# A change to a kernel

A Trainium2 kernel in raw Bass. Each change is traced through the code before it is run; then its result is given, and at the end why.

## The inputs

From the reference program:

~~~python
D_MODEL = 1024
BATCH = 1
SEQ = 512
DEPTH = 1
MEM_LEN = 256
POOL_WINDOWS = (2, 4, 8, 16)
POOL_GROUPS = 4
POOL_GROUP_DIM = D_MODEL // 8
POOL_DIM = POOL_GROUPS * POOL_GROUP_DIM
MLA_HEADS = 8
QK_NOPE_DIM = 128
QK_ROPE_DIM = 64
V_HEAD_DIM = 128
Q_LORA_RANK = 384
KV_LORA_RANK = 256
MLA_V_DIM = MLA_HEADS * V_HEAD_DIM
ROPE_THETA = 10000.0
Q_BLOCK = 128
XATTN_HEADS = 4
XATTN_HEAD_DIM = 128
XATTN_DIM = XATTN_HEADS * XATTN_HEAD_DIM
N_BRANCHES = 3
IN_SPLIT_SIZES = (POOL_DIM, Q_LORA_RANK, KV_LORA_RANK, QK_ROPE_DIM, XATTN_DIM, N_BRANCHES * D_MODEL)
D_IN = sum(IN_SPLIT_SIZES)
N_GROUPS = 4
EXPERTS_PER_GROUP = 8
N_EXPERTS = N_GROUPS * EXPERTS_PER_GROUP
TOP_K = 2
D_EXPERT = D_MODEL // 4
MOE_BLOCK = 128
RMS_EPS = 1e-6
NEG_INF = -1e30
DEPTH_2 = 2
HEAD_DIM = 64
A_Q_HEADS = 8
A_KV_HEADS = 2
WINDOW = 128
B_HEADS = 8
WIN_ROWS = 8
WIN_COLS = 16
QCOLS = 16
KCOLS = QCOLS + WIN_COLS
C_Q_HEADS = 8
C_KV_HEADS = 2
A_Q = A_Q_HEADS * HEAD_DIM
BRANCH_WIDTH = A_Q
def setup_inputs(seed=0):
    out = dict(first_inputs(seed))
    for name, value in second_inputs(seed + 1).items():
        if name != "x":
            out[name + "_2"] = value
    return out
def setup_inputs(seed=0):
    import zlib
    import numpy as np
    out = dict(_drawn_inputs(seed))
    spreads = {}
    factors = {'gate_b': 3.481,
     'q_norm_g': 3.494,
     'mem_norm_g': 3.924,
     'b_router_group': 5.914,
     'b_router_expert': 4.364,
     'ffn1_norm_2': 4.73,
     'mix_norm_2': 8.0,
     'sink_a_2': 8.0,
     'rpb_b_2': 6.037,
     'qnorm_c_2': 8.0,
     'knorm_c_2': 8.0,
     'ffn2_norm_2': 4.974,
     'final_norm_2': 2.728}
    for name, (base, spread) in spreads.items():
        noise = np.random.default_rng([zlib.crc32(name.encode()), seed]).standard_normal(out[name].shape)
        drawn = base * np.exp(spread * noise) if base else spread * noise
        out[name] = __import__('jax').numpy.asarray(drawn.astype(out[name].dtype))
    for name, factor in factors.items():
        out[name] = (out[name] * factor).astype(out[name].dtype)
    return out
~~~

## The kernel

This version passes the check below. Parts that the changes do not touch are left out, as marked.

~~~python
import math
from contextlib import ExitStack, contextmanager
import numpy as np
import concourse.bass as bass
from concourse import mybir
F32 = mybir.dt.float32
F32R = mybir.dt.float32r
I32 = mybir.dt.int32
ALU = mybir.AluOpType
ACT = mybir.ActivationFunctionType
AX = mybir.AxisListType
P = 128
D = 1024
DC = D // P
SEQ = 512
META = 16
L = SEQ + META
MEM = 256
HALF = L // 2
BANK = 512
# ... lines 21 to 25 left out
PANEL = 8
N_FF = 2816 // P
QUAD = 4
GROUPS = (8, 8, 6)
LAST_UNITS = GROUPS[-1]
PAIRS = N_FF
CHAINED = 1
BLOCK = QUAD * P
ORDER = [k + QUAD * high for k in range(QUAD) for high in range(2)]
EXPERTS = 32
N_GROUPS = 4
PER_GROUP = 8
# ... lines 38 to 56 left out
G1 = {}
# ... lines 58 to 60 left out
    G1[_name] = _at
# ... lines 62 to 69 left out
class Tally:
# ... lines 71 to 74 left out
    def now(self, name):
        value = self.n.get(name, 0)
        for register, per in self.open:
            if per.get(name, 0):
                value = register * per[name] + value
        return value
    def next(self, name, k=1):
        self.n[name] = self.n.get(name, 0) + k
        return self.now(name)
# ... lines 84 to 88 left out
    def acc(self, b=None):
        if b is None:
            b, self.turn = self.turn, (self.turn + 1) % N_ACC
        return b, self.next(("acc", b))
    @contextmanager
    def loop(self, eng, times, first=0, **per):
        per = {(("acc", int(k[3:])) if k.startswith("acc") else k): v for k, v in per.items()}
        assert per["panel"] % 2 == 0, "a loop's body takes panels from both slots alike"
        before = dict(self.n)
# ... lines 98 to 108 left out
def flat(ap):
    return ap.rearrange("p a b -> p (a b)")
def token_tiles(full):
    return [(META + P * i, P) for i in range(SEQ // P)] + [(0, META)] if full else [(P * i, P) for i in range(SEQ // P)]
PANELS_1 = 88
# ... lines 114 to 132 left out
class Step:
    def __init__(self, M, scores, lo, hi, turns, values, scale, mode="plain", table=None, head=None,
                 opens=False, closes=False, to=None, sink=None):
        self.M, self.scores, self.lo, self.hi, self.turns, self.values = M, scores, lo, hi, turns, values
        self.scale, self.mode, self.table, self.head = scale, mode, table, head
        self.opens, self.closes, self.to, self.sink = opens, closes, to, sink
class Product:
# ... lines 140 to 148 stand in the diff
CORNER = {C11: (0, 0, W_BANK, A12), C22: (1, 1, V_BANK, S3), C12: (0, 1, Q_BANK, S4), C21: (1, 0, EDGE, A22)}
class Pair:
    def __init__(self, M, query, keys, n, tiles, out, table=None, sink=None, opens=True, closes=True, to=None, late=False,
# ... lines 152 to 154 left out
        self.table, self.sink, self.opens, self.closes, self.to, self.late = table, sink, opens, closes, to, late
class Shape:
    def __init__(self, wide, slots, stride, tiles, scale):
        self.wide, self.slots, self.stride, self.tiles, self.scale = wide, slots, stride, tiles, scale
# ... lines 159 to 169 left out
def build(nc, mem, x, meta, positions, tables, g1, g2, tab, w8, w6, wp, wexp, y, rows_in, rows_out):
# ... lines 171 to 175 left out
    with ctx:
        X = sb("X", [P, DC, L])
        at = nc.sbuf_base
        h_hi = sb("h_hi", [P, DC, L], F32R)
        e_h_hi = nc.alloc_sbuf_tensor_at("e_h_hi", [P, 2 * W_COLS], F32, offset=at)
        at = nc.sbuf_base
        h_lo = sb("h_lo", [P, DC, L], F32R)
        e_h_lo = nc.alloc_sbuf_tensor_at("e_h_lo", [P, 2 * W_COLS], F32, offset=at)
        at = nc.sbuf_base
        fast_hi = sb("fast_hi", [P, QUAD, 7 * HALF], F32R)
        hid_hi = nc.alloc_sbuf_tensor_at("hid_hi", [P, HID, L], F32R, offset=at)
        e_hid_hi = nc.alloc_sbuf_tensor_at("e_hid_hi", [P, PARTS * W_COLS], F32, offset=at)
        at = nc.sbuf_base
        fast_lo = sb("fast_lo", [P, QUAD, 7 * HALF], F32R)
# ... lines 190 to 192 left out
        raw = sb("raw", [P, 2, PANEL * P])
        at = nc.sbuf_base
        w_hi = sb("w_hi", [P, 2, PANEL * P], F32R)
        e_w_hi = nc.alloc_sbuf_tensor_at("e_w_hi", [P, W_COLS], F32, offset=at)
        at = nc.sbuf_base
        w_lo = sb("w_lo", [P, 2, PANEL * P], F32R)
        e_w_lo = nc.alloc_sbuf_tensor_at("e_w_lo", [P, W_COLS], F32, offset=at)
        qb = sb("qb", [P, 4, L])
        at = nc.sbuf_base
# ... lines 202 to 206 left out
        at = nc.sbuf_base
# ... lines 208 to 211 left out
        at = nc.sbuf_base
# ... lines 213 to 216 left out
        at = nc.sbuf_base
# ... lines 218 to 220 left out
        at = nc.sbuf_base
# ... lines 222 to 228 left out
        p1 = sb("p1", [P, N_G1])
# ... lines 230 to 236 left out
        ps = ctx.enter_context(nc.psum_tensor("ps", [P, 2 * N_ACC, BANK], F32))
# ... lines 238 to 265 left out
        lo_done = sem("lo_done")
        acc_full = [sem(f"acc_full{i}") for i in range(N_ACC)]
        acc_free = [sem(f"acc_free{i}") for i in range(N_ACC)]
# ... lines 269 to 306 left out
        product_done = sem("product_done")
# ... lines 308 to 310 left out
        v_added = sem("v_added")
# ... lines 312 to 314 left out
        norm_full = sem("norm_full")
        root_ready = sem("root_ready")
        v_scaled = sem("v_scaled")
        b_ready = sem("b_ready")
        picked_used = sem("picked_used")
        v_ready = sem("v_ready")
        v_hi = sem("v_hi")
# ... lines 322 to 352 left out
        def acc(b, n):
            return ps[:, 2 * b:2 * b + 2, 0:HALF] if n == L else ps[:, 2 * b, 0:n]
# ... lines 355 to 362 left out
        def grouped_pairs(kind, meta=True):
# ... lines 364 to 366 left out
            for j in range(4):
                for i in range(4):
# ... lines 369 to 377 left out
                    pairs.append(Pair(
# ... lines 379 to 383 left out
                        late=j == 3, turns=turns))
# ... lines 385 to 437 left out
        inverse = kb[:, 0, :]
# ... lines 439 to 474 left out
        def stretch(tile, at, n=E_COLS):
# ... lines 476 to 507 left out
        last_root = merged[:, 4, 0:SEQ]
        joint_sum = e_h_hi[:, 5 * L:5 * L + SEQ]
        joint_gain, joint_weight = s_all[:, 448:448 + DC], sinks[:, 0:DC]
# ... lines 511 to 532 left out
        def v_halves(m, first=False):
            src = e_h_hi if first else flat(merged[:, 1:5, :])
            return src[:, 0:8 * m].rearrange("p (a c) -> p a c", c=m)
        fifth_product = s_all[:, 2 * L + BLOCK:2 * L + BLOCK + HALF]
# ... lines 537 to 548 left out
        def _(pe):
# ... lines 550 to 556 left out
            def take(b=None):
                b, k = T.acc(b)
                pe.wait_ge(acc_free[b], k)
                return b
# ... lines 561 to 609 left out
            def linear(n, acts, ready=None, b=None):
                if ready is None:
                    slot = T.n.get("panel", 0) % 2
# ... lines 613 to 616 left out
                slot = panel()
# ... lines 618 to 744 left out
            def merge(n, o_at, deep, written=None, at=0):
# ... lines 746 to 748 left out
                with T.loop(pe, 2, **(MERGE8 if deep else MERGE4)):
                    for two in range(2):
# ... lines 751 to 755 left out
                        else:
# ... lines 757 to 759 left out
                            slot = panel()
# ... lines 761 to 811 left out
            with T.loop(pe, MLA_PAIRS, **MLA_LOOP):
                slot = panel()
                product(take(), SEQ, [w(slot, k) for k in range(3)], cq)
                slot = panel()
# ... lines 816 to 818 left out
                for one in range(2):
                    slot = panel()
# ... lines 821 to 831 left out
            slot = panel()
# ... lines 833 to 839 left out
            slot = panel()
# ... lines 841 to 985 left out
            for c in range(DC):
# ... lines 987 to 989 left out
                pe.matmul(ps[upper, 2 * b, :], joint_weight[:, c:c + 1].to_broadcast([P, P // 2]), sq[:, META:L],
                          start=c == 0, stop=c == DC - 1)
# ... lines 992 to 998 stand in the diff
                step = number // PAIRS
                for i, one in enumerate(PRODUCTS):
                    if i == A11:
                        if opens:
# ... lines 1003 to 1008 stand in the diff
                        if opens:
                            pe.wait_ge(acc_free[1], T.now(("acc", 1)) + 1)
                        if number:
                            pe.wait_ge(corner_taken, 4 * (number - 1) + C22 + 1)
                    if i == S2:
# ... lines 1014 to 1016 left out
                    if i == A22:
                        pe.wait_ge(v_added, number + 1)
                    if first and i in (A11, S2, A12):
                        pe.wait_ge(b_ready, 3 * QUAD * step + {A11: 10, S2: 11, A12: 12}[i])
# ... lines 1021 to 1030 left out
                    by, count = one.low
                    if by == "pool":
                        pe.wait_ge(pair_lo_pool, 4 * number + count)
                    else:
                        pe.wait_ge(pair_lo_dve, 3 * number + count)
                    for k in range(QUAD):
                        ins = part(k, lo, fast_hi, False, k == QUAD - 1)
                    ins.then_inc(product_done, 1)
                    if i == S1 and behind is not None:
                        behind()
            def ffn(step, n=L):
                def norm():
                    pe.wait_ge(sums_ready, T.next("sums"))
                    for bank, at, m in halves(n):
                        ins = pe.matmul(ps[:, Q_BANK + bank, 0:m], ones, merged[:, 0, at:at + m], start=True, stop=True)
                    ins.then_inc(norm_full, 1)
                at = PAIRS * step
                for g, units in enumerate(GROUPS):
                    for q in range(units):
                        first = g == 0 and q == 0
                        unit_pair(at + q, n, q == 0, first, norm if first else None)
# ... lines 1052 to 1054 left out
                    for d in range(DC):
                        slot = T.n.get("panel", 0) % 2
# ... lines 1057 to 1061 left out
                        for k in range(units):
                            if d == 0 and k == 0:
                                pe.wait_ge(corner_taken, taken + C11 + 1)
# ... lines 1065 to 1072 left out
                        pe.wait_ge(lo_done, number + 2)
# ... lines 1074 to 1151 left out
        def _(act):
            T = Tally()
            def split(m, count, width=PANEL):
                slot = m % 2
                act.wait_ge(raw_in[slot], 16 * count + 16)
                act.activation(w_hi[:, slot, 0:width * P], raw[:, slot, 0:width * P], ACT.Copy).then_inc(hi_done, 1)
            def full(b=None):
                b, k = T.acc(b)
                act.wait_ge(acc_full[b], k)
                return b, k
# ... lines 1162 to 1166 left out
            def root(b, out, n, of):
                act.activation(out, acc(b, n), ACT.Sqrt, bias=table("eps"), scale=1.0 / of).then_inc(acc_free[b], 1)
# ... lines 1169 to 1179 left out
            def attention(steps, kind, base=0):
                def exps(t):
# ... lines 1182 to 1187 left out
                    if s.mode == "plain":
                        act.activation(out, score_bank(t)[0:s.M, s.lo:s.hi], ACT.Exp, bias=top,
                                       scale=s.scale, accum_out=total).then_inc(acc_free[b], 1)
# ... lines 1191 to 1353 left out
            for t in range(4):
# ... lines 1355 to 1360 left out
                act.activation(h_rows[t], acc_flat(t), ACT.Copy, scale=token_root[:, t:t + 1]).then_inc(acc_free[t], 1)
# ... lines 1362 to 1364 left out
            def keep_rows(s):
# ... lines 1366 to 1368 left out
                act.activation(y_rows[s % 2], acc_flat(2), ACT.Copy).then_inc(y_row, 1)
# ... lines 1370 to 1387 left out
            for b in range(N_ACC):
                T.acc(b)
            for t in range(4):
# ... lines 1391 to 1398 stand in the diff
            def pair_high(number, i):
                if i == A11:
                    act.wait_ge(pair_in[number % 2], 16 * (1 + number % 2) * (number // 2 + 1))
                elif i not in RAW:
                    act.wait_ge({S1: s_one, S2: s_two, S3: s_three, S4: s_four}[i], number + 1)
                if number:
                    act.wait_ge(product_done, 7 * (number - 1) + i + 1)
                src = s_banks[i] if i in s_banks else s_one_at if i == S1 else pair_raw(number, RAW[i])
# ... lines 1407 to 1413 stand in the diff
                    operand_high(k, m, v, 4, 3)
                else:
                    operand_high(k, m, v, 0, 2)
            def operand_chunk(step, d, gain, n, then=PANEL):
                m, (k, high) = n // 2, divmod(d, 2)
                c, v = ORDER[d], v_halves(n // 2)
                b, count = full(d % 2)
                T.next("panel")
                split(T.n["panel"] + 1, T.half("panel", 1), then)
                act.wait_ge(acc_free[b], count + 1)
# ... lines 1424 to 1430 stand in the diff
            def mixer_chunk(d, gain, n):
                b, k = full(d % 2)
                T.next("panel")
                split(T.n["panel"] + 1, T.half("panel", 1), LAST_UNITS if d < DC - 2 else PANEL)
                act.wait_ge(acc_free[b], k + 1)
                x = X[:, d, L - n:L]
                act.activation(hid_hi[:, d, 0:n], x, ACT.Copy, scale=gain[0][:, gain[1] + d:gain[1] + d + 1]).then_inc(x_hi, 1)
                act.activation(chunk_squares(d, n), x, ACT.Square).then_inc(x_squared, 1)
            def last_chunk(d, n):
# ... lines 1440 to 1444 left out
                act.activation(chunk_squares(d, n), X[:, d, L - n:L], ACT.Square).then_inc(x_squared, 1)
            def corner(number, j, one, m):
                act.wait_ge(corner_scaled, 4 * number + one + 1)
                at = corner_at(number, one, m)
                if number % 2 == 0:
                    act.activation(at, at, ACT.Silu).then_inc(corner_acted, 1)
                else:
                    act.activation(unit_part(h_hi, j, one, m), at, ACT.Copy).then_inc(corner_acted, 1)
            def ffn(step, n=L, load_layer=None):
                m = n // 2
                number = PAIRS * step
                for g, units in enumerate(GROUPS):
                    for q in range(units):
                        j, first = q // 2, g == 0 and q == 0
                        more = chained(number)
                        act.wait_ge(product_done, 7 * number + A11 + 1)
                        if number:
                            act.wait_ge(corner_taken, 4 * (number - 1) + C11 + 1)
                        act.activation(ps[:, W_BANK, 0:m], ps[:, bank_of(number, EDGE), 0:m], ACT.Copy).then_inc(w_begun, 1)
                        if first:
                            act.wait_ge(norm_full, step + 1)
                            src = ps[:, Q_BANK:Q_BANK + 2, 0:HALF] if n == L else ps[:, Q_BANK, 0:n]
                            act.activation(as_acc(inverse[:, 0:n], n), src, ACT.Sqrt, scale=1.0 / D).then_inc(root_ready, 1)
# ... lines 1468 to 1472 left out
                        if more:
                            pair_high(number + 1, A11)
                        act.wait_ge(product_done, 7 * number + S1 + 1)
                        if number:
                            act.wait_ge(v_added, number)
                        act.activation(fifth_product[:, 0:m], ps[:, V_BANK, 0:m], ACT.Copy).then_inc(fifth_kept, 1)
# ... lines 1479 to 1490 stand in the diff
                            pair_high(number + 1, S4)
                        corner(number, j, C12, m)
                        if q == units - 1:
                            corner(number, j, C21, m)
                            if more:
# ... lines 1496 to 1500 left out
            def mixer(layer, n, at):
                meta = n == L
                for kind in "abc":
                    if kind != "b":
                        table_at = COLUMNS["cos_" + kind][0]
                        act.dma_start(flat(cs[:, :, :]), tables[:, table_at:table_at + 2 * L]).then_inc(table_in, 16)
                    if kind == "b":
                        with T.loop(act, 2, **(PAIRED_LOOP if meta else CLOSING_LOOP)) as g:
                            for c in range(2):
# ... lines 1510 to 1518 left out
                                act.activation(vb_flat[:, P * FIRST_TILE:P * (FIRST_TILE + 8)], acc_flat(b), ACT.Copy).then_inc(acc_free[b], 1)
                                paired_attention(blocked_pairs(meta), BLOCKED_B)
                    else:
# ... lines 1522 to 1528 left out
                        def query_root(j):
# ... lines 1530 to 1533 left out
                            act.activation(q_root[:, 8 * j:8 * j + 8], ps[:, 2 * b, 0:8], ACT.Sqrt,
                                           bias=table("eps"), scale=1.0 / 64).then_inc(acc_free[b], 1)
                        def swap(c, b=None):
                            m, first = (n, at) if c else (L, 0)
                            src = t32[:, c % 3, first:L] if b is None else acc(b, m)
                            for to in range(4):
                                rows_to, rows_from = slice(32 * to, 32 * to + 32), slice(32 * (to ^ 1), 32 * (to ^ 1) + 32)
                                out = swapped_at[rows_to, c, first:L]
                                act.activation(out if b is None else as_acc(out, m), src[rows_from], ACT.Copy).then_inc(swapped, 1)
# ... lines 1543 to 1549 left out
                        else:
# ... lines 1551 to 1563 left out
                            T.next("raw")
                        T.acc(ACC_O)
                        paired_attention(grouped_pairs(kind, meta), GROUPED_A if kind == "a" else GROUPED_C)
# ... lines 1567 to 1573 stand in the diff
            for b in range(N_ACC):
                act.wait_ge(src_ready, T.next("src"))
                if b == 0:
                    act.dma_start(near, tables[0:64, COLUMNS["near"][0]:COLUMNS["near"][0] + COLUMNS["near"][1]])\
# ... lines 1578 to 1592 stand in the diff
                n, at = (SEQ, META) if closing else (L, 0)
                ffn(2 * layer, L, layer)
                act.wait_ge(layer_in, 16 * (layer + 1))
# ... lines 1596 to 1608 left out
        def _(ve):
            T = Tally()
            def full(b=None):
                b, k = T.acc(b)
                ve.wait_ge(acc_full[b], k)
                return b, k
            def skip(b=None):
                return T.acc(b)
            def settle():
                ve.drain()
            def rows(ap, n):
                return as_acc(ap, n)
            def two_parts(hi, lo, value, signal):
                ve.tensor_scalar(hi, value, 1.0, None, ALU.mult)
                settle()
                ve.tensor_tensor(lo, value, hi.bitcast(F32), ALU.subtract).then_inc(signal, 1)
# ... lines 1625 to 1706 left out
            low, high = slice(0, 64), slice(64, 128)
            def attention(steps, kind, base=0):
                def first(t):
# ... lines 1710 to 1754 left out
            def paired_attention(pairs, shape, where, begun=None, later=None):
                scored, turned, exped, kept = T.now("p_scores"), T.now("p_turned"), T.now("p_exp"), T.now("p_spread")
                def first(t, h):
# ... lines 1758 to 1904 left out
            def route():
                per, width = 4, N_GROUPS + PER_GROUP
# ... lines 1907 to 1913 left out
                D = s_sb[:, 1, 0:per * EXPERTS]
# ... lines 1915 to 1994 left out
                count = ps[:, 2 * b, per * EXPERTS:(per + 1) * EXPERTS]
# ... lines 1996 to 2026 left out
                ve.tensor_tensor(at_column[:, :, :], in_steps(column_of, P), same_all(route_table("count"), P), ALU.is_equal)
# ... lines 2028 to 2257 left out
            final_gain, first_gain = p1[:, G1["final"]:G1["final"] + DC], p1[:, G1["ffn1"]:G1["ffn1"] + DC]
# ... lines 2259 to 2263 left out
            for t in range(4):
                first, second = picked[0][t], picked[1][t]
                ve.wait_ge(weighed, t + 1)
                ve.scalar_tensor_tensor(first, second, share[:, 4 + t:5 + t], first, ALU.mult, ALU.add).then_inc(summed, 1)
            def pair_sum(number, i):
                if i == S3:
                    ve.wait_ge(pair_in[number % 2], 16 * (1 + number % 2) * (number // 2 + 1))
                    ve.tensor_tensor(s_banks[S3], pair_raw(number, 0), pair_raw(number, 1), ALU.subtract).then_inc(s_three, 1)
                elif i == S2:
                    ve.wait_ge(s_one, number + 1)
                    ve.tensor_tensor(s_banks[S2], s_one_at, pair_raw(number, 0), ALU.subtract).then_inc(s_two, 1)
                else:
                    settle()
                    ve.tensor_tensor(s_banks[S4], pair_raw(number, 2), s_banks[S2], ALU.subtract).then_inc(s_four, 1)
            def pair_low(number, i):
                ve.wait_ge(pair_hi, 7 * number + i + 1)
# ... lines 2280 to 2296 stand in the diff
                    operand_low(k, m, v, 2, 2)
                    operand_low(k, m, v, 4, 3)
                else:
                    operand_low(k, m, v, 0, 2)
# ... lines 2301 to 2306 left out
            def operand_chunk(d, n):
                k, high = divmod(d, 2)
                ve.wait_ge(v_scaled, T.next("v_scaled"))
                operand_parts(k, high, n // 2, v_halves(n // 2), lambda: add_squares(d, n))
            def mixer_chunk(d, gain, n):
                ve.wait_ge(x_hi, T.next("x_hi"))
                ve.scalar_tensor_tensor(hid_lo[:, d, 0:n], X[:, d, L - n:L], p_of(gain, d), hid_hi[:, d, 0:n].bitcast(F32),
                                        ALU.mult, ALU.subtract).then_inc(h_ready, 1)
                add_squares(d, n)
            def scale_corner(number, one, m):
                row, half, _, behind = CORNER[one]
                ve.wait_ge(product_done, 7 * number + behind + 1)
                at = corner_at(number, one, m)
                by = silu_at(one, m) if number % 2 else inverse[:, half * m:(half + 1) * m]
                ve.tensor_tensor(at, at, by, ALU.mult).then_inc(corner_scaled, 1)
            def take_corner(number, j, one, m):
                half = CORNER[one][1]
                ve.wait_ge(corner_acted, 4 * number + one + 1)
                at = corner_at(number, one, m)
                if number % 2:
                    ins = ve.tensor_tensor(unit_part(h_lo, j, one, m), at, unit_part(h_hi, j, one, m).bitcast(F32), ALU.subtract)
                else:
                    ins = ve.tensor_tensor(silu_at(one, m), at, inverse[:, half * m:(half + 1) * m], ALU.mult)
                ins.then_inc(corner_taken, 1)
            def ffn(step, n=L):
                m = n // 2
                number = PAIRS * step
                for g, units in enumerate(GROUPS):
                    for q in range(units):
                        j, first, more = q // 2, g == 0 and q == 0, chained(number)
                        edge, v_at = ps[:, bank_of(number, EDGE), 0:m], ps[:, V_BANK, 0:m]
# ... lines 2338 to 2342 left out
                        if q:
                            take_corner(number - 1, (q - 1) // 2, C12, m)
                            take_corner(number - 1, (q - 1) // 2, C21, m)
                        if first:
                            ve.wait_ge(root_ready, step + 1)
                        ve.wait_ge(product_done, 7 * number + S2 + 1)
# ... lines 2349 to 2369 stand in the diff
                        scale_corner(number, C12, m)
                        if more:
                            pair_low(number + 1, S4)
                        if q == units - 1:
                            scale_corner(number, C21, m)
# ... lines 2375 to 2387 left out
            def mixer(n, at, number):
# ... lines 2389 to 2395 left out
                for kind in "abc":
                    if kind == "b":
                        with T.loop(ve, 2, **(PAIRED_LOOP if meta else CLOSING_LOOP)) as g:
                            for c in range(2):
# ... lines 2400 to 2427 left out
                                def chunk(to, c=c, g=g):
                                    cols, count = (slice(0, META), META) if to == "meta" else (slice(META, L), BANK)
# ... lines 2430 to 2536 left out
                settle()
                ve.memset(merged[:, 0, :], EPS * D / P)
# ... lines 2539 to 2561 stand in the diff
                    ve.memset(merged[0:P // 2, 0, :], 0.0)
                    ve.memset(joint_sum[P // 2:P, :], 0.0)
                x_two = X[:, 2 * b:2 * b + 2, META:L]
                ve.tensor_tensor(x_two, x_two, ps[:, 2 * b:2 * b + 2, :], ALU.add).then_inc(acc_free[b], 1)
                ve.drain().then_inc(src_ready, 1)
                if b == N_ACC - 1:
# ... lines 2568 to 2576 stand in the diff
                    ve.tensor_scalar(merged[upper, 0, META:L], ps[upper, 2 * b, :], 1.0 / rows_n, EPS * EPS * D / rows_n,
                                     ALU.mult, ALU.add)
# ... lines 2579 to 2591 stand in the diff
                ve.reciprocal(last_root, last_root)
                settle()
            def scale_final(c):
                x_c = x_seq(c)
                ve.scalar_tensor_tensor(x_c, x_c, p_of((p1, G1["final"]), c), last_root, ALU.mult, ALU.mult)
# ... lines 2597 to 2618 left out
        def _(pool):
            T = Tally()
            pool.sem_inc(lo_done, 2)
            def low_part(width):
# ... lines 2623 to 2631 stand in the diff
                    low_part(width)
            def sum_one(number):
                pool.wait_ge(pair_in[number % 2], 16 * (1 + number % 2) * (number // 2 + 1))
                if number:
                    pool.wait_ge(s_two, number)
                    pool.wait_ge(pair_lo_pool, 4 * (number - 1) + 2)
                else:
                    pool.wait_ge(picked_used, 1)
                pool.tensor_tensor(s_one_at, pair_raw(number, 1), pair_raw(number, 3), ALU.add).then_inc(s_one, 1)
            def pair_lows(number, which):
                for i in which:
# ... lines 2643 to 2649 left out
                    pool.tensor_tensor(lo_at(i), src, hi_at(i).bitcast(F32), ALU.subtract).then_inc(pair_lo_pool, 1)
            def pair_work(number):
                pair_lows(number, (A11, S1))
                if chained(number):
                    sum_one(number + 1)
                pair_lows(number, (A12, A22))
# ... lines 2656 to 2689 left out
            for m in range(OVERFLOW // 2):
# ... lines 2691 to 2702 left out
                if n + 2 < BASE_STEPS:
                    x_gather(place(n + 3), n + 3)
                y_scatter(out_place(n), n)
# ... lines 2706 to 2715 stand in the diff
                    for q in range(units):
                        if chained(number):
                            pair_work(number + 1)
# ... lines 2719 to 2722 left out
                    if g < len(GROUPS) - 1 or step < 2 * LAYERS - 1:
                        for d in range(2):
                            low_part(LAST_UNITS if g == len(GROUPS) - 2 else PANEL)
                if step % 2 == 0:
# ... lines 2727 to 2737 stand in the diff
        def _(sp):
            T = Tally()
            for half in range(2):
                chunks = slice(DC // 2 * half, DC // 2 * (half + 1))
                sp.dma_start(X[:, chunks, META:L], x[:, chunks, :]).then_inc(x_in[half], 16)
            sp.dma_start(mem_raw[:, 0:DC * MEM], mem).then_inc(mem_in, 16)
            sp.dma_start(X[:, :, 0:META], meta).then_inc(rest_in, 16)
            def load(width):
                m = T.n.get("panel", 0)
                sp.wait_ge(lo_done, T.next("panel"))
                at = T.now("w8")
                T.next("w8")
                src = w8[bass.ds(at, 1), :, 0:width * P].rearrange("a p n -> (a p) n")
                sp.dma_start(raw[:, m % 2, 0:width * P], src).then_inc(raw_in[m % 2], 16)
# ... lines 2752 to 2755 left out
            def load_last():
                m = T.n.get("panel", 0)
                sp.wait_ge(lo_done, T.next("panel"))
# ... lines 2759 to 2762 left out
            def load_pair(number):
                if number > 1:
                    sp.wait_ge(pair_lo_pool, 4 * (number - 1))
                if number % 2 == 0:
                    sp.dma_start(flat(qb[:, :, :])[:, 0:4 * BLOCK], wp[number, :, :]).then_inc(pair_in[0], 16)
# ... lines 2768 to 2802 left out
            for t in range(4):
                for slot in range(2):
                    at = SEQ * slot + P * t
                    sp.dma_start(picked[slot][t], rows_out[at:at + P, :]).then_inc(picked_in[t], 16)
# ... lines 2807 to 2814 left out
            for step in range(2 * LAYERS):
                number = PAIRS * step
                closing = step == 2 * LAYERS - 1
                for g, units in enumerate(GROUPS):
# ... lines 2819 to 2822 left out
                    for d in range(DC):
                        if (g == 1 and d >= DC // 2) or (g == 2 and d < DC // 2):
                            load_last()
                        elif g < 2 or not closing:
# ... lines 2827 to 2837 stand in the diff
                sp.dma_start(y[:, c, :], merged[:, c, 0:SEQ]).then_inc(y_out, 16)
            sp.wait_ge(y_out, 16 * DC)
def chunks_first(a):
# ... lines 2841 to 2843 left out
def panels_of(blocks, width=PANEL):
    out = np.zeros((P, width * P), np.float32)
    at = 0
# ... lines 2847 to 2850 left out
def block_of(w, k, n, width=P):
    return w[P * k:P * (k + 1), n:n + width]
def constant_tables():
    t = np.zeros((P, N_COLUMNS), np.float32)
    def put(name, a):
        at, n = COLUMNS[name]
# ... lines 2857 to 2875 left out
    put("count", np.tile(np.arange(P), (P, 1)))
    slot, tile = np.arange(8)[None, :] // 4, np.arange(8)[None, :] % 4
# ... lines 2878 to 2881 left out
    after = np.where(p[None, :] <= p[:, None], 0, NEG)
    put("causal", np.concatenate([np.zeros((P, SEQ - P)), after], axis=1))
    before = np.where(p[None, :] >= p[:, None], 0, NEG)
# ... lines 2885 to 2903 left out
    def cols(w, n, k_chunks, width=P):
# ... lines 2905 to 2952 left out
        at = 0
# ... lines 2954 to 2969 left out
        def two_heads(at, j, within=np.arange(64)):
# ... lines 2971 to 2973 left out
        at = {"a": 0, "b": 768, "c": 2304}
# ... lines 2975 to 2997 left out
        both = np.concatenate([a["w_gate_e"][0][e], a["w_up_e"][0][e]], axis=1)
# ... lines 2999 to 3016 left out
        at = np.where(seen, (2 * WIN_COLS - 1) * (key_row - row + 7) + off, 15 * (2 * WIN_COLS - 1))
        at = np.broadcast_to(at, (8, WIN_COLS, 8, KEY_COLS)).reshape(P, BLOCK_KEYS)
# ... lines 3019 to 3057 left out
~~~

## The check

Each version is built for the chip and then run in the instruction-level simulator with its race detector on. The run must end, and the outputs must be finite and agree with the reference within bounds. A version can fail by a data race, a semaphore race, a deadlock, NaN or inf, wrong values, a read of memory that it has not written, or a refusal by the build. The simulator fills memory that was never written with NaN and refuses most reads of bytes that still belong to an earlier tile.

## Change 1, to the kernel above

~~~diff
--- before.py
+++ after.py
@@ -140,9 +140,9 @@
     def __init__(self, bank, opens, acts, low):
         self.bank, self.opens, self.acts, self.low = bank, opens, acts, low
 EDGE, W_BANK, V_BANK, Q_BANK, EDGE_ODD = range(5)
-PRODUCTS = [Product(EDGE, True, 0, ("pool", 1)), Product(V_BANK, True, 1, ("pool", 2)), Product(EDGE, False, 2, ("dve", 1)),
-            Product(W_BANK, False, 4, ("pool", 3)), Product(EDGE, False, 3, ("dve", 2)), Product(Q_BANK, False, 6, ("dve", 3)),
-            Product(EDGE, False, 5, ("pool", 4))]
+PRODUCTS = [Product(EDGE, True, 1, ("pool", 1)), Product(V_BANK, True, 0, ("pool", 2)), Product(EDGE, False, 2, ("dve", 1)),
+            Product(W_BANK, False, 5, ("pool", 3)), Product(EDGE, False, 3, ("dve", 2)), Product(Q_BANK, False, 6, ("dve", 3)),
+            Product(EDGE, False, 4, ("pool", 4))]
 A11, S1, S2, A12, S3, S4, A22 = range(7)
 RAW = {A11: 0, A12: 2, A22: 3}
 C11, C22, C12, C21 = range(4)
@@ -992,7 +992,7 @@
                 ins = pe.matmul(ps[upper, 2 * b + 1, 0:META], ones[:, 0:P // 2], sq[:, 0:META], start=c == 0, stop=c == DC - 1)
             ins.then_inc(acc_full[b], 1)
             pe.wait_ge(joint_ready, 1)
-            b = take(1)
+            b = take(2)
             pe.matmul(ps[:, 2 * b, :], ones, joint_sum, start=True, stop=True).then_inc(acc_full[b], 1)
             def unit_pair(number, n, opens, first, behind):
                 m = n // 2
@@ -1003,6 +1003,8 @@
                             pe.wait_ge(acc_free[0], T.now(("acc", 0)) + 1)
                         if number == 0:
                             pe.matmul(ps[:, W_BANK, 0:m], ident, const[:, 0:m], start=True, stop=True)
+                        if number == 1:
+                            pe.wait_ge(acc_free[2], T.now(("acc", 2)) + 1)
                         if number > 1:
                             pe.wait_ge(corner_taken, 4 * (number - 1))
                     if i == S1:
@@ -1391,8 +1393,6 @@
                 first = picked[0][t]
                 act.wait_ge(picked_in[t], 32)
                 act.activation(first, first, ACT.Copy, scale=share[:, t:t + 1]).then_inc(weighed, 1)
-            for one in range(2):
-                split(PANELS_1 + one, PANELS_1 // 2)
             def sum_root(n=L, b=None):
                 b, k = full(b)
                 act.activation(as_acc(t32[:, 1, 0:n], n), acc(b, n), ACT.Sqrt, scale=1.0 / D).then_inc(acc_free[b], 1)
@@ -1407,7 +1407,8 @@
                 act.activation(hi_at(i), src, ACT.Copy).then_inc(pair_hi, 1)
             def operand_high(k, m, v, at, count):
                 act.wait_ge(v_ready, T.next("v"))
-                act.activation(fast_hi[:, k, at * m:(at + count) * m], flat(v[:, at:at + count, :]), ACT.Copy).then_inc(v_hi, 1)
+                first = at + (at > 0)
+                act.activation(fast_hi[:, k, at * m:(at + count) * m], flat(v[:, first:first + count, :]), ACT.Copy).then_inc(v_hi, 1)
             def operand_highs(k, high, m, v):
                 if high:
                     operand_high(k, m, v, 2, 2)
@@ -1424,7 +1425,7 @@
                 if k:
                     act.wait_ge(b_ready, 3 * QUAD * step + 3 * k - 1 + high)
                 x = X[:, c, L - n:L]
-                act.activation(v[:, 4:8:2, :] if high else v[:, 0:8:7, :], x.rearrange("p (a c) -> p a c", c=m), ACT.Copy,
+                act.activation(flat(v[:, 6:8, :] if high else v[:, 1:3, :]), x, ACT.Copy,
                                scale=gain[0][:, gain[1] + c:gain[1] + c + 1]).then_inc(v_scaled, 1)
                 act.activation(chunk_squares(d, n), x, ACT.Square).then_inc(x_squared, 1)
                 operand_highs(k, high, m, v)
@@ -1479,12 +1480,9 @@
                         if more:
                             pair_high(number + 1, S1)
                             pair_high(number + 1, S2)
-                        if not first:
-                            corner(number, j, C11, m)
+                        corner(number, j, C11, m)
                         if more:
                             pair_high(number + 1, A12)
-                        if first:
-                            corner(number, j, C11, m)
                         corner(number, j, C22, m)
                         if more:
                             pair_high(number + 1, S3)
@@ -1567,7 +1565,7 @@
                     merge(n, False)
                 for d in range(DC):
                     operand_chunk(2 * layer + 1, d, (p2, G2["ffn2"]), n)
-                    for i in {3: (A11, S1), 4: (S2, A12), 5: (S3, S4, A22)}.get(d, ()):
+                    for i in {2: (A11, S1), 3: (S2, A12), 4: (S3, S4, A22)}.get(d, ()):
                         pair_high(PAIRS * (2 * layer + 1), i)
             act.dma_start(masks[:, :], tables[:, COLUMNS["band"][0]:COLUMNS["band"][0] + COLUMNS["band"][1]])\
                .then_inc(table_in, 16)
@@ -1578,15 +1576,33 @@
                        .then_inc(table_in, 16)
                 for c in (2 * b, 2 * b + 1):
                     act.activation(last_squares(c), X[:, c, :], ACT.Square).then_inc(squares, 1)
+            def first_operand(c):
+                v, high = v_halves(HALF, c % 2 == 0), c // QUAD
+                out = flat(v[:, 6:8, :] if high else v[:, 1:3, :])
+                act.activation(out[:, 0:META], X[:, c, 0:META], ACT.Copy, scale=p1[:, G1["ffn1"] + c:G1["ffn1"] + c + 1])
+                act.activation(out[:, META:L], X[:, c, META:L], ACT.Copy, scale=joint_gain[:, c:c + 1]).then_inc(v_scaled, 1)
+            first_operand(0)
+            first_operand(QUAD)
             for k in range(QUAD):
-                for high in range(2):
-                    operand_highs(k, high, HALF, v_halves(HALF, True))
+                v = v_halves(HALF, k % 2 == 0)
+                if k == 0:
+                    first_operand(1)
+                operand_highs(k, 0, HALF, v)
+                if k == 0:
+                    first_operand(QUAD + 1)
+                operand_highs(k, 1, HALF, v)
+                if k + 2 < QUAD:
+                    act.wait_ge(b_ready, 3 * k + 3)
+                    first_operand(k + 2)
+                    first_operand(QUAD + k + 2)
                 for i in {2: (A11, S1), 3: (S2, A12, S3, S4, A22)}.get(k, ()):
                     pair_high(0, i)
-                if k == 2:
-                    T.acc(0)
-                    b, count = full(1)
-                    root(b, last_root, SEQ, D)
+            T.acc(0)
+            b, count = full(2)
+            act.wait_ge(b_ready, 3 * QUAD)
+            root(b, last_root, SEQ, D)
+            for one in range(2):
+                split(PANELS_1 + one, PANELS_1 // 2)
             T.next("raw", 2 * MEM_LOOP["raw"] + 1 + MLA_PAIRS * MLA_LOOP["raw"])
             for layer in range(LAYERS):
                 closing = layer == LAYERS - 1
@@ -2280,17 +2296,17 @@
                 ve.tensor_tensor(lo_at(i), s_banks[i], hi_at(i).bitcast(F32), ALU.subtract).then_inc(pair_lo_dve, 1)
             def operand_low(k, m, v, at, count):
                 ve.wait_ge(v_hi, T.next("v"))
-                cols = slice(at * m, (at + count) * m)
-                ve.tensor_tensor(fast_lo[:, k, cols], flat(v[:, at:at + count, :]), fast_hi[:, k, cols].bitcast(F32),
+                cols, first = slice(at * m, (at + count) * m), at + (at > 0)
+                ve.tensor_tensor(fast_lo[:, k, cols], flat(v[:, first:first + count, :]), fast_hi[:, k, cols].bitcast(F32),
                                  ALU.subtract).then_inc(b_ready, 1)
             def operand_parts(k, high, m, v, between=None):
                 if high:
-                    ve.tensor_tensor(v[:, 2:4, :], v[:, 6:7, :].to_broadcast([P, 2, m]), v[:, 1:8:6, :],
+                    ve.tensor_tensor(v[:, 3:5, :], v[:, 7:8, :].to_broadcast([P, 2, m]), v[:, 0:3:2, :],
                                      ALU.subtract).then_inc(v_ready, 1)
                     settle()
-                    ve.tensor_tensor(v[:, 5, :], v[:, 4, :], v[:, 2, :], ALU.subtract).then_inc(v_ready, 1)
+                    ve.tensor_tensor(v[:, 5, :], v[:, 6, :], v[:, 3, :], ALU.subtract).then_inc(v_ready, 1)
                 else:
-                    ve.tensor_tensor(v[:, 1, :], v[:, 7, :], v[:, 0, :], ALU.subtract).then_inc(v_ready, 1)
+                    ve.tensor_tensor(v[:, 0, :], v[:, 2, :], v[:, 1, :], ALU.subtract).then_inc(v_ready, 1)
                 if between is not None:
                     between()
                 if high:
@@ -2349,21 +2365,27 @@
                         ve.wait_ge(fifth_kept, number + 1)
                         settle()
                         ve.tensor_tensor(ps[:, Q_BANK, 0:m], edge, fifth_product[:, 0:m], ALU.add).then_inc(q_begun, 1)
-                        if more:
+                        if first:
+                            ve.reciprocal(inverse[:, 0:m], inverse[:, 0:m])
+                            settle()
+                        else:
+                            if more:
+                                pair_sum(number + 1, S3)
+                                pair_low(number + 1, S2)
+                                pair_sum(number + 1, S4)
+                            scale_corner(number, C11, m)
+                        ve.wait_ge(product_done, 7 * number + S3 + 1)
+                        ve.tensor_tensor(v_at, edge, fifth_product[:, 0:m], ALU.add).then_inc(v_added, 1)
+                        if first:
+                            scale_corner(number, C11, m)
+                            ve.reciprocal(inverse[:, m:n], inverse[:, m:n])
+                        settle()
+                        scale_corner(number, C22, m)
+                        take_corner(number, j, C11, m)
+                        if first:
                             pair_sum(number + 1, S3)
                             pair_low(number + 1, S2)
                             pair_sum(number + 1, S4)
-                        if not first:
-                            scale_corner(number, C11, m)
-                        ve.wait_ge(product_done, 7 * number + S3 + 1)
-                        ve.tensor_tensor(v_at, edge, fifth_product[:, 0:m], ALU.add).then_inc(v_added, 1)
-                        settle()
-                        if first:
-                            ve.reciprocal(inverse[:, 0:n], inverse[:, 0:n])
-                            settle()
-                            scale_corner(number, C11, m)
-                        scale_corner(number, C22, m)
-                        take_corner(number, j, C11, m)
                         if more:
                             pair_low(number + 1, S3)
                         take_corner(number, j, C22, m)
@@ -2539,23 +2561,16 @@
                 for d in range(DC):
                     add_to_x(n, ORDER[d], cols=slice(at, L), b=d % 2)
                     operand_chunk(d, n)
-                    if d == 3:
+                    if d == 2:
                         pair_sum(number, S2)
                         pair_sum(number, S3)
-                    if d == 5:
+                    if d == 3:
                         pair_low(number, S2)
                         pair_sum(number, S4)
-                    if d == 6:
+                    if d == 4:
                         pair_low(number, S3)
                         pair_low(number, S4)
             upper, rows_n = slice(P // 2, P), P // 2
-            def scaled_chunk(c):
-                v, high = v_halves(HALF, True), c // QUAD
-                early, late = v[:, 4 if high else 0, :], v[:, 6 if high else 7, :]
-                ve.tensor_scalar(early[:, 0:META], X[:, c, 0:META], first_gain[:, c:c + 1], None, ALU.mult)
-                ve.tensor_scalar(early[:, META:HALF], X[:, c, META:HALF], joint_gain[:, c:c + 1], None, ALU.mult)
-                ve.tensor_scalar(late, X[:, c, HALF:L], joint_gain[:, c:c + 1], None, ALU.mult)
-                settle()
             for b in range(N_ACC):
                 full(b)
                 if b == 0:
@@ -2568,9 +2583,9 @@
                     ve.drain().then_inc(picked_used, 1)
             for k in range(QUAD):
                 for high in range(2):
-                    scaled_chunk(k + QUAD * high)
-                    operand_parts(k, high, HALF, v_halves(HALF, True))
-                if k == 1:
+                    ve.wait_ge(v_scaled, T.next("v_scaled"))
+                    operand_parts(k, high, HALF, v_halves(HALF, k % 2 == 0))
+                if k == 0:
                     b, count = full(0)
                     ve.tensor_scalar(joint_sum[0:rows_n, :], ps[0:rows_n, 2 * b, :], 1.0 / rows_n, None, ALU.mult)
                     ve.drain().then_inc(joint_ready, 1)
@@ -2579,13 +2594,14 @@
                     ve.tensor_scalar(merged[upper, 0, 0:META], ps[upper, 2 * b + 1, 0:META], 1.0 / rows_n, EPS * D / rows_n,
                                      ALU.mult, ALU.add).then_inc(acc_free[b], 1)
                     ve.drain().then_inc(sums_ready, 1)
+                if k == 2:
                     pair_sum(0, S2)
                     pair_sum(0, S3)
             pair_low(0, S2)
             pair_sum(0, S4)
             pair_low(0, S3)
             pair_low(0, S4)
-            final_root = skip(1)
+            final_root = skip(2)
             ve.memset(vb_flat[:, P * META_TILE:P * (META_TILE + 1)], 0.0)
             def invert_final():
                 ve.wait_ge(acc_free[final_root[0]], final_root[1] + 1)
@@ -2623,9 +2639,9 @@
                 m = T.n.get("panel", 0)
                 slot = m % 2
                 pool.wait_ge(hi_done, T.next("panel"))
-                cols = slice(0, width * P)
-                pool.tensor_tensor(w_lo[:, slot, cols], raw[:, slot, cols], w_hi[:, slot, cols].bitcast(F32),
-                                   ALU.subtract).then_inc(lo_done, 1)
+                for cols in (slice(0, width // 2 * P), slice(width // 2 * P, width * P)):
+                    ins = pool.tensor_tensor(w_lo[:, slot, cols], raw[:, slot, cols], w_hi[:, slot, cols].bitcast(F32), ALU.subtract)
+                ins.then_inc(lo_done, 1)
             def several(n, width=PANEL):
                 with T.loop(pool, n // 2, panel=2):
                     low_part(width)
@@ -2706,10 +2722,10 @@
                 w_gather(m, 2)
             y_scatter(out_place(n + 1), n + 1)
             y_scatter(o_out_place(m), BASE_STEPS + m)
+            sum_one(0)
+            pair_work(0)
             low_part(PANEL)
             low_part(PANEL)
-            sum_one(0)
-            pair_work(0)
             for step in range(2 * LAYERS):
                 number = PAIRS * step
                 for g, units in enumerate(GROUPS):
@@ -2727,11 +2743,11 @@
                     several(MIX_PANELS - DC)
                     for d in range(DC):
                         low_part(PANEL)
+                        if d == 1:
+                            sum_one(number)
                         if d == 2:
-                            sum_one(number)
-                        if d == 3:
                             pair_lows(number, (A11, S1))
-                        if d == 5:
+                        if d == 4:
                             sum_one(number + 1)
                             pair_lows(number, (A12, A22))
         @block.sync
@@ -2827,11 +2843,10 @@
                             load(PANEL)
                 if step % 2 == 0:
                     several(MIX_PANELS - DC)
-                    load(PANEL)
                     sp.wait_ge(merged_ready, DC * (2 + step // 2))
                     load_pair(number)
                     load_pair(number + 1)
-                    for d in range(DC - 1):
+                    for d in range(DC):
                         load(PANEL)
             for c in range(DC):
                 sp.wait_ge(y_ready, c + 1)
~~~

### Trace

1. Hunks in order.
- PRODUCTS: operand slots of A11, S1, A12, A22 become 1, 0, 5, 4.
- PE: the joint sum takes acc 2 (bank 4) instead of acc 1; pair 1 waits `acc_free[2]`.
- ACT: the early splits of panels 88 and 89 go; `operand_high` reads shifted v rows; the chunk is written contiguously to v rows 1:3 or 6:8.
- ACT ffn: corner C11 always precedes A12's high part. Mixer `pair_high` comes one chunk earlier.
- ACT start: `first_operand` builds operands, with v alternating between `e_h_hi` and `merged[:, 1:5]`; root from acc 2; splits last.
- DVE: v formulas; reciprocal in two halves; pair sums for the first pair later; mixer pair work earlier; `scaled_chunk` gone; `skip(2)`.
- Pool: `low_part` in two instructions; pair 0 before the two panels; mixer pair work earlier.
- SP: pair loads one panel earlier.

2. Do the slots agree with the formulas? Old rows: v0=B11, v1=B12-B11, v2=B22-v1, v3=B22-B12, v4=B21, v5=B21-v2, v6=B22. New: v1=B11, v2=B12, v6=B21, v7=B22, `v[:, 0]`=v2-v1, `v[:, 3:5]`=v7-(v0, v2), since `0:3:2` selects 0 and 2, and v5=v6-v3. `first = at + (at > 0)` copies v0,v1 to slots 0,1; v3,v4 to 2,3; v5,v6,v7 to 4,5,6. A11 takes slot 1=B11, S1 slot 0, A12 slot 5=B21, A22 slot 4=v5; S2, S3 and S4 keep 2, 3 and 6. Every product receives its old operand. `operand_low` has the same shift, and the b_ready marks 10, 11, 12 still fit slots 0:2, 2:4, 4:7.

3. Are v rows overwritten early in `operand_chunk`? For k=1 the low chunk waits 3-1=2. By then DVE has subtracted the low part (count 1), and has read v2 for v4 before count 2. The high chunk waits 3, after v5..v7 are read. ACT's own reads preceded v_hi, which DVE awaited. Shapes: `flat(v[:, 1:3, :])` is [P, 2m]=[P, n], as is x. No early overwrite.

4. First operands by hand. ACT writes chunks 0, 4, 1, then takes high(0,0), writes 5, takes high(0,1). DVE takes v_scaled 1..8 in order low0, high0, low1, high1, and ACT's order 0, 4, 1, 5, 2, 6, 3, 7 matches. DVE's v_ready 1 needs only v_scaled 1, ACT's first copy needs v_ready 1, DVE's low needs v_hi 1: no circle. Before chunks 2 and 6 ACT waits b_ready 3, before 3 and 7 b_ready 6, which are the last reads of that v buffer. X is ordered by the four src_ready waits, each raised on a DVE drain. The writer of joint_gain is left out; DVE formerly read it in this phase.

5. Does v collide with others? In `e_h_hi` v covers columns 0..4L; joint_sum begins at 5L. In `merged` it covers rows 1..4; the sums use row 0. last_root is row 4, written by `root` only after `act.wait_ge(b_ready, 3 * QUAD)`=12, when every v read is done. Earlier users of merged rows 1..4 and the location of last_squares are left out; the printed lines name no conflict.

6. Two ACT instructions fill one chunk and only the second increments; the Pool halves do the same. Can the first be unseen? The Trainium skill's PSUM page says ScalarE and GpSimdE queues are strict FIFO, and on the GPSIMD page each core runs its own share of its instructions in sequence, with completion taken when all cores have finished. The halves read and write disjoint columns of the core's own partitions, so the later increment covers both. Widths 8 and 6 split 4+4 and 3+3.

7. Bank 4. acc 2 is banks 4 and 5; the sum writes `ps[:, 4, :]`, and `acc(2, SEQ)` reads only that bank. PE, ACT and DVE each now count acc 2 once and acc 1 not at all: `take(2)`, `full(2)`, `skip(2)`. With count c, PE takes at acc_free[2]=c and root raises c+1. Pair 1, whose EDGE is EDGE_ODD by its name, waits T.now+1=c+1. Pair 0's S1 waits acc_free[1] at its own count plus 1, which DVE's b=1 addition raised. invert_final waits c+1, the root's increment. Closed.

8. Can the start lock? DVE reaches joint_ready after k=0, needing only ACT's squares and k=0 operands. PE then makes the sum. ACT reaches A11 and S1 at k=2, needing s_one from Pool. Pool's sum_one(0) needs pair_in[0] and picked_used; the latter comes before DVE's k loop. pair_work(0) takes highs 1 and 2, then sum_one(1) needs s_two 1 from DVE at k=2, then A12 and A22 need ACT's k=3 list. S4's sum follows S2's low, whose high ACT gives first. No circle among these engines.

9. Pool now handles pair 0 before panels 88 and 89, so does SP load pairs 0 and 1 without panel 90, whose load waits on panel 88's low part? The `load_last` ranges show SP runs four panels ahead of a group. The lines that preload before the step loop are left out, so their order cannot be read. Two panels plus the pairs would close it; the printed lines show no circle.

10. Mixer with M=MIX_PANELS. SP has loaded through M-5 before the pair loads (formerly M-4). Pool at d=0 and d=1 handles M-6 and M-5, then sum_one, which needs no later panel. Panel M-5's load waits for M-7's low part, split before chunk 0. ACT at d=2 gets s_one; DVE at d=2 makes S2 and S3; ACT at d=3 supplies S2's high; DVE at d=3 makes S4; ACT at d=4 takes S3, S4, A22; Pool at d=4 has s_two, then takes A12 and A22. SP's removed load and Pool's moved sum fit each other.

11. ffn, first pair. DVE inverts columns 0:m and settles, then scales C11 (half 0); it inverts m:n and settles before C22 (half 1). ACT gives highs S1 and S2, then waits corner_scaled for C11, which DVE raises before its S3 and S4 sums of pair 1. DVE's S3 sum follows take C11; ACT needs s_three only after C22, already scaled. DVE's low S3 then finds its high. Later pairs keep the non-first order. Counts C11 then C22 hold. No lock.

12. Weighing: renumbering, accumulator counts and ring order all trace through. The riskiest new access is the use of merged rows as v beside last_root, closed by `act.wait_ge(b_ready, 3 * QUAD)`. What remains is the unseen SP order at the start, which could only hang. The forecast is a pass.

Verdict before the run: it passes the check (chance of passing: 77 in 100).

### Result

The version failed with a data race.

~~~text
PsumBankConflict: PSUM bank conflict (core 0): Activation READ(ps) and the earlier PE WRITE(ps) both use PSUM bank 4, partitions 0-31, and nothing orders them: the earlier instruction is PE instruction #3272 and engine Activation is only synchronized with PE instructions through #3245.
Prior Instruction I-3459 :  PE Matmult out=[dt.float32@ps_set+2048:[[4096, 128], [1, 264]]] in=[dt.float32@merged_set+264:[[4224, 128], [1, 264]], dt.float32@const_set+128:[[522, 128], [1, 128]]] start_tensor_calc=True stop_tensor_calc=True tile_size=(128, 128) tile_position=(0, 0)  update:S[norm_full]++1
Current Instruction I-24306 : ACT Activation wait:S[b_ready]>=12 out=[dt.float32@merged_set+2112:[[4224, 128], [1, 512]]] in=[dt.float32@ps_set+2048:[[4096, 128], [1, 512]], dt.float32@const_set+512:[[522, 128], [1, 1]], 0.0009765625, 0] func=ActivationFunctionType.Sqrt  update:S[acc_free2]++1
~~~

## Trying a fix

The message names ACT's `root(b, last_root, SEQ, D)`: it waits `b_ready>=12`, reads `ps` from 2048 with 512 columns and raises `acc_free2`. The earlier PE write, with `norm_full`, is `norm`. With `Q_BANK` 3 its second half writes `ps[:, Q_BANK + bank, 0:m]`, 3 + 1 = bank 4, 264 columns. `take(2)` moved the joint sum into that same bank 4. `norm` runs behind pair 0's S1, but the change waits for `acc_free[2]` only at pair 1's A11. So `norm` overwrites the sum before the root reads it; step 7 of the trace missed this first user. PE has to wait for the root before `norm` at step 0. Moving the wait there keeps acc 2 and lets A11 and S1 start beforehand. Pair 1 follows in PE order, so its own wait becomes redundant.

~~~diff
--- before.py
+++ after.py
@@ -1004,6 +1004,4 @@
                         if number == 0:
                             pe.matmul(ps[:, W_BANK, 0:m], ident, const[:, 0:m], start=True, stop=True)
-                        if number == 1:
-                            pe.wait_ge(acc_free[2], T.now(("acc", 2)) + 1)
                         if number > 1:
                             pe.wait_ge(corner_taken, 4 * (number - 1))
@@ -1043,4 +1041,6 @@
             def ffn(step, n=L):
                 def norm():
+                    if step == 0:
+                        pe.wait_ge(acc_free[2], T.now(("acc", 2)) + 1)
                     pe.wait_ge(sums_ready, T.next("sums"))
                     for bank, at, m in halves(n):
~~~

PE's count for acc 2 is unchanged between `take(2)` and `norm`, so the wait asks for exactly the root's increment. Before that root, ACT needs the joint sum, the pair 0 sums and `b_ready` 12; DVE and Pool supply the last two without any pair product, so the earlier wait closes no circle in the printed code. Bank 3 stays covered by `acc_free[1]`. The unseen SP order at the start and later reordered work remain the main risks; a pass is expected. Chance of passing: 85 in 100.

The patched version passed the check.

The pass bears out the cause and cures the fault: the root's read is now ordered before `norm`'s bank 4 write, with acc 2 kept. The rest of pair 0, from S2 on, stands behind the new wait in PE's order. Dropping pair 1's wait was tested only together with the new one. The simulator pass is the whole evidence, as the patched version was not run on a chip.

## Why change 1 failed

The rule that decides the case is in the message and on the Trainium skill's PSUM page: two engines' accesses to one bank × quadrant need a semaphore between them. Before the change the sum used acc 1, bank 2, and pair 0's S1 wait on `acc_free[1]` covered the root before `norm` ran.

Results on a chip would be wrong if the write comes first: the start=True matmul replaces columns 0:264 of the joint sum. The same page adds that simultaneous access raises `PSUM_COLLISION`.

The trace in hindsight. Step 7 went wrong. It closed bank 4 with "Pair 1, whose EDGE is EDGE_ODD by its name, waits T.now+1=c+1", assuming without a check that pair 1's EDGE is the first later PE write to that bank. The printed lines show an earlier one: ACT's read `ps[:, Q_BANK:Q_BANK + 2, 0:HALF]` names banks 3 and 4 outright as what `norm` fills, and `unit_pair(at + q, n, q == 0, first, norm if first else None)` places `norm` in pair 0.

Step 11 walked the first pair without visiting `norm`, and step 12 therefore named `merged` rows as the riskiest access. Its claim that what remained was the unseen SP order at the start was false too, since a race remained as well. Step 5 did check `last_root` against v, but the hazard lay at the root's PSUM source, not its output. The trace named no second fault; the start order left open in step 9 did not hang in the patched version's run.

To carry over. When an accumulator moves to another PSUM bank, list every access to that bank in the same quadrants, including PE's own and those addressed by a base plus an index such as `Q_BANK + bank`, and check that each is ordered against the accumulator's own accesses. Here that means that the wait on its reader stands before the first later write in PE's program order.
